# A change to a kernel

A Trainium2 kernel in raw Bass. Each change is traced through the code before it is run; then its result is given, and at the end why.

## The inputs

From the reference program:

~~~python
D_MODEL = 1024
BATCH = 1
SEQ = 128
DEPTH = 2
DEC_BATCH = 1
DEC_SEQ = 512
PAST_LEN = 128
GRID_W = 64
H_A = 4
DK_A = 128
DV_A = 128
CONV_K = 3
CHUNK = 64
H_B = 4
DQK_B = 64
DV_B = 2 * DQK_B
H_C = 8
NOPE_C = 128
ROPE_C = 64
V_C = 128
Q_LORA = 384
KV_LORA = 256
D_FF = 2816
N_EXPERTS = 8
TOP_K = 2
D_FF_EXPERT = 1408
ROPE_BASE = 10000.0
Q_BLOCK = 128
EPS = 1e-6
EVEN_IN_SIZES = (H_A * DK_A, H_A * DK_A, H_A * DV_A, H_A * DV_A, H_A, H_A, H_A, H_A,
                 H_B * 2 * DQK_B, H_B * 2 * DQK_B, H_B * DV_B)
EVEN_IN = sum(EVEN_IN_SIZES)
ODD_IN = Q_LORA + KV_LORA + ROPE_C
kernel_name = 'hybrid_deltanet_diffattn_mla_dit_step'
f32 = jnp.float32
~~~

The reference program's inputs, by name, type and shape:

~~~text
x_prompt: float32 [1, 128, 1024]
x_sample: float32 [1, 512, 1024]
state_delta: float32 [1, 1, 2, 4, 128, 128]
cache_diff_k: float32 [1, 1, 4, 128, 128]
cache_diff_v: float32 [1, 1, 4, 128, 128]
cache_mla_ckv: float32 [1, 1, 128, 256]
cache_mla_krope: float32 [1, 1, 128, 64]
c: float32 [1, 1024]
c_ctx: float32 [1024]
mod_w: float32 [2, 1024, 6144]
mod_b: float32 [2, 6144]
norm_mix: float32 [2, 1024]
norm_ffn: float32 [2, 1024]
final_norm: float32 [1024]
ev_w_in: float32 [1, 1024, 3600]
ev_conv_w: float32 [1, 3, 1536]
ev_a_log: float32 [1, 2, 4]
ev_dt_bias: float32 [1, 2, 4]
ev_onorm: float32 [1, 128]
ev_lambda: float32 [1, 4, 64]
ev_subln: float32 [1, 128]
ev_w_out: float32 [1, 1024, 1024]
ffn_w_gu: float32 [1, 1024, 5632]
ffn_w_down: float32 [1, 2816, 1024]
od_w_in: float32 [1, 1024, 704]
od_q_norm: float32 [1, 384]
od_kv_norm: float32 [1, 256]
od_w_uq: float32 [1, 384, 1536]
od_w_ukv: float32 [1, 256, 2048]
od_w_out: float32 [1, 1024, 1024]
moe_router: float32 [1, 1024, 8]
moe_w_gu: float32 [1, 8, 1024, 2816]
moe_w_down: float32 [1, 8, 1408, 1024]
~~~

## The kernel

This version passes the check below. Parts that the changes do not touch are left out, as marked.

~~~python
from contextlib import ExitStack
import numpy as np
import concourse.bass as bass
from concourse import mybir
ALU = mybir.AluOpType
ACT = mybir.ActivationFunctionType
AX = mybir.AxisListType
F32 = mybir.dt.float32
U32 = mybir.dt.uint32
I32 = mybir.dt.int32
F32R = mybir.dt.float32r
P = 128
D = 1024
KD = D // P
# ... lines 15 to 17 left out
T = SEQ + DEC_SEQ
NT = T // P
HT = T // 2
# ... lines 21 to 24 left out
ROPE = 64
FC = 2816 // P
NE = 8
EC = 1408 // P
WS = 5
WB = 2048
# ... lines 31 to 47 left out
assert C_ROT - C_NEG == WB
# ... lines 49 to 51 left out
class Ring:
    def __init__(self, slots):
        self.slots, self.used, self.stages = slots, [0] * slots, {}
    def plan(self, stage, each, turns=1):
# ... lines 56 to 58 left out
    def use(self, stage, j, turn=0):
        before, per, _, _ = self.stages[stage]
        s = j % self.slots
        return s, turn * per[s] + before[s] + j // self.slots
class Steps:
    def __init__(self, eng, sem):
        self.eng, self.sem, self.n, self.off = eng, sem, 0, 0
    def did(self, ins):
        ins.then_inc(self.sem, 1)
        self.n += 1
    def sync(self):
        self.eng.wait_ge(self.sem, self.n + self.off)
# ... lines 71 to 96 left out
def program(nc, I, O):
    with ExitStack() as ctx:
        def sb(name, shape, dt=F32):
            return ctx.enter_context(nc.sbuf_tensor(name, shape, dt))
        def sem(name):
            return ctx.enter_context(nc.semaphore(name))
        with ExitStack() as plain:
            cst = plain.enter_context(nc.sbuf_tensor("cst", [P, CST], F32))
            wring = plain.enter_context(nc.sbuf_tensor("wring", [P, WS, WB], F32))
            hT = plain.enter_context(nc.sbuf_tensor("hT", [P, KD, T], F32))
# ... lines 107 to 109 left out
        wring_x = sb("wring_x", [P, WS, WB], F32R)
        hT_x, tmp_x = sb("hT_x", [P, KD * T], F32R), sb("tmp_x", [P, KD * T], F32R)
        arena_x = sb("arena_x", [P, 25600 - 1024], F32R)
        wslot = [wring[:, s, :] for s in range(WS)] + [cst[:, C_NEG:C_ROT]]
        wslot_x = [wring_x[:, s, :] for s in range(WS)] + [cst_x[:, C_NEG:C_ROT]]
# ... lines 115 to 137 left out
        def pair(slot, n=HT):
            return ps[:, slot, :].rearrange("p (b n) -> p b n", b=2)[:, :, 0:n]
# ... lines 140 to 147 left out
        def exact(base, *shape):
            names = "abc"[:len(shape)]
            return arena_x[:, base:base + int(np.prod(shape))].rearrange(
                f"p ({' '.join(names)}) -> p {' '.join(names)}", **dict(zip(names, shape)))
# ... lines 152 to 168 left out
        Sst = [hT[:, :, :].rearrange("p k t -> p (k t)")[:, i * 1024:(i + 1) * 1024] for i in range(2)]
# ... lines 170 to 176 left out
        mrow = hT[:, 3, P:T]
        fh = [v.rearrange("p (k t) -> p k t", k=KD) for v in (tmp_x[:, :], hT_x[:, :])]
        actT = chunks(0, FC, T)
        hhi, hlo = exact(0, NT, D), exact(5120, NT, D)
        whi = [exact(10240, 3, WB)[:, s, :] for s in range(3)] + [exact(0, 3, WB)[:, s, :] for s in range(3)]
        ahi, alo = exact(16384, EC, IT), exact(19200, EC, IT)
        sel = exact(22016, NT, IT)
        hrow = [tmp[:, t * D:(t + 1) * D] for t in range(4)] + [arena[:, 23296:24320]]
        yrow = [tmp[:, h * 1024:(h + 1) * 1024].rearrange("p (m n) -> p m n", m=2) for h in range(2)]
        xt = tmp[:, 2048:4096].rearrange("p (m c) -> p m c", m=2)
        yg = chunks(0, 2 * NT, D)
        xg = hT_x[:, 0:4096].rearrange("p (q r n) -> p q r n", q=4, r=2)
        act_x = exact(0, FC, T)
        act_lead = ([fh[i][:, k, :] for i in range(2) for k in range(KD)] + [exact(21504, 4, T)[:, k, :] for k in range(4)]
                    + [exact(FC * T, 2, T)[:, k, :] for k in range(2)])
# ... lines 192 to 197 stand in the diff
        pC = tmp[:, 0:2 * T].rearrange("p (b t) -> p b t", b=2)
        aC = tmp[:, 2 * T:4 * T].rearrange("p (b t) -> p b t", b=2)
        qraw = tmp[:, 4 * T:6 * T].rearrange("p (b t) -> p b t", b=2)
        g_, beta, gcum, glast, eg, ed, el = (dsm[:, i, :, :, :] for i in range(7))
        w_full = [sem(f"w_full{s}") for s in range(WS + 1)]
        ps_full = [sem(f"ps_full{s}") for s in range(4)]
        ps_free = [sem(f"ps_free{s}") for s in range(4)]
        end_full = [sem(f"end_full{s}") for s in range(4)]
        end_free = [sem(f"end_free{s}") for s in range(4)]
        act_step = sem("act_step")
        dve_step = sem("dve_step")
        consts_in, x_in, caches_in, mla_caches_in, state_in = (
            sem(n) for n in ("consts_in", "x_in", "caches_in", "mla_caches_in", "state_in"))
        csilu_ready, crow_ready, lam_ready, modA_ready = (
            sem(n) for n in ("csilu_ready", "crow_ready", "lam_ready", "modA_ready"))
        sq_ready, hs_ready, h_ready = (sem(n) for n in ("sq_ready", "hs_ready", "h_ready"))
        conv_ready, qkv_ready, cn_sq, cn_out = (sem(n) for n in ("conv_ready", "qkv_ready", "cn_sq", "cn_out"))
        gate_in, gate_e, gate_l, g_ready = (sem(n) for n in ("gate_in", "gate_e", "gate_l", "g_ready"))
        decay_in, decay_out = sem("decay_in"), sem("decay_out")
        x_init, eb_ready, diag_ready, xt_ready, pool_step = (
            sem(n) for n in ("x_init", "eb_ready", "diag_ready", "xt_ready", "pool_step"))
        z_out, z_in, x_ready, x_out, xc_in = ([sem(f"{n}{d}") for d in range(2)]
                                              for n in ("z_out", "z_in", "x_ready", "x_out", "xc_in"))
        cm_ready = [sem(f"cm_ready{lv}") for lv in (5, 6)]
        mx_ready, a_ready = sem("mx_ready"), sem("a_ready")
        gb_ready, e_in, e_out, c_ready, dt_ready = (
            sem(n) for n in ("gb_ready", "e_in", "e_out", "c_ready", "dt_ready"))
        s_zero, r_ready, vd_ready = sem("s_zero"), sem("r_ready"), sem("vd_ready")
        os_ready, od_ready, on_ready = sem("os_ready"), sem("od_ready"), sem("on_ready")
        top_ready, top_exp = sem("top_ready"), sem("top_exp")
        hhi_ready, oh_ready, items_ready, sel_ready, silu_ready = (
            sem(n) for n in ("hhi_ready", "oh_ready", "items_ready", "sel_ready", "silu_ready"))
        hrow_ready, slot_ready, rows_dma, y_rows_out, rows_back, x_rows_in, xhi_ready, w_used = (
            sem(n) for n in ("hrow_ready", "slot_ready", "rows_dma", "y_rows_out", "rows_back", "x_rows_in", "xhi_ready", "w_used"))
        yg_in = [sem(f"yg_in{t}") for t in range(NT)]
        ya_ready, yc_ready, fsq_ready, out_ready = (
# ... lines 234 to 239 stand in the diff
        kv_out, state_out, mla_out, y_out = (sem(n) for n in ("kv_out", "state_out", "mla_out", "y_out"))
        astep = Steps(nc.scalar, act_step)
        R = Ring(4)
        plan_b, plan_c = attention_plan(H, 2), attention_plan(HC, 1)
        rope_order = [("P", 0)] + [x for c in range(1, 8) for x in (("P", c), ("R", c - 1))] + [("R", 7)]
        uq_order = [("P", 0)] + [x for c in range(1, 4) for x in (("P", c), ("R", c - 1))] + [("R", 3)]
# ... lines 246 to 265 left out
        for stage, each, turns in (
                ("lam", 2, 1), ("mod", 4, MOD_FIRST // 2), ("norm0", 1, 1), ("qkv", 12, 1), ("z", 4, 1), ("gat", 1, 1),
# ... lines 268 to 278 left out
        def slot_use(stage, j, turn=0):
            if stage in R_end.stages:
                return *R_end.use(stage, j, turn), end_full, end_free
            return *R.use(stage, j, turn), ps_full, ps_free
        def filled(last, stage, j, turn=0):
            s, _, written, _ = slot_use(stage, j, turn)
            last.then_inc(written[s], 1)
        def freed(last, stage, j, turn=0):
            s, _, _, free = slot_use(stage, j, turn)
            last.then_inc(free[s], 1)
        def take(stage, j, turn=0):
            s, n, _, free = slot_use(stage, j, turn)
            if not (isinstance(n, int) and n == 0):
                nc.tensor.wait_ge(free[s], n)
            return s
        def full(eng, stage, j, turn=0):
            s, n, written, _ = slot_use(stage, j, turn)
            eng.wait_ge(written[s], n + 1)
            return s
        def done(eng, stage, j, turn=0):
            s, n, _, free = slot_use(stage, j, turn)
            eng.wait_ge(free[s], n + 1)
        loads = {
            "mod": (I["w_mod"][0:MOD_FIRST], WB, 2, MOD_FIRST // 2, lambda j: ("mod", j)),
            "qkv": (I["w_ev"][0:6], WB, 6, 1, lambda j: ("qkv", 2 * j + 1)),
            "z": (I["w_ev"][6:8], WB, 2, 1, lambda j: ("z", 2 * j + 1)),
            "gat": (I["w_evg"], KD * 16, 1, 1, lambda j: ("gat", 0)),
            "qk": (I["w_ev"][8:12], WB, 4, 1, lambda j: ("qk", rope_order.index(("P", 2 * j + 1)))),
            "vb": (I["w_ev"][12:14], WB, 2, 1, lambda j: ("vb", NT - 1)),
            "mod2": (I["w_mod"][MOD_FIRST:MODS], WB, MODS - MOD_FIRST, 1,
                     lambda j: ("tri", TRI.index(("mA", j))) if j < MOD_SCAN else
                     ("scan", STEP.index(("mA", j))) if j < MOD_END else ("omod", OMOD.index(("mA", j)))),
            "eo": (I["w_eo"], WB, 2, 2, lambda j: ("eo", 2 * j + 1)),
            "fgu": (I["w_gu"], WB, FC, 1, lambda j: ("fgu", 2 * j + 1)),
            "fdn": (I["w_dn"], LK * P, 4, 4, lambda j: ("fdn", j // 2)),
            "oi": (I["w_oi"], WB, 3, 1, lambda j: ("oi", 2 * j + 1)),
            "uqn": (I["w_uq"][0:2], 1536, 2, 1, lambda j: ("uqn", 4 * j + 3)),
            "uqr": (I["w_uq"][2:3], 1536, 1, 1, lambda j: ("uqr", uq_order.index(("P", 3)))),
            "kn": (I["w_ukv"][0:1], WB, 1, 1, lambda j: ("kn", HC - 1)),
            "vv": (I["w_ukv"][1:2], WB, 1, 1, lambda j: ("vv", NT)),
            "oo": (I["w_oo"], WB, 2, 2, lambda j: ("oo", 2 * j + 1)),
            "rt": (I["w_rt"], 64, 1, 1, lambda j: ("rt", 0)),
            "moe": (None, WB, EC + 6, ITEMS, None),
# ... lines 322 to 324 left out
        place = {what: i for i, what in enumerate(order)}
        def wuse(stage, j, turn=0):
            if stage != "moe":
                i = place[stage, j, turn]
                return i % WS, i // WS
            s = j % (WS + 1)
            before = (len(order) - s + WS - 1) // WS if s < WS else 0
            per = (EC + 6 - s + WS) // (WS + 1)
            return s, turn * per + before + j // (WS + 1)
        def block(stage, j, turn=0):
            s, n = wuse(stage, j, turn)
            nc.tensor.wait_ge(w_full[s], 16 * (n + 1))
            return wring[:, s, :]
        def load(sync, stage, j, turn=0, expert=0):
            dram, size, each, _, _ = loads[stage]
            s, n = wuse(stage, j, turn)
# ... lines 341 to 355 left out
            sync.dma_start(wslot[s][:, 0:size], src.rearrange("a p n -> p (a n)")).then_inc(w_full[s], 16)
# ... lines 357 to 395 left out
        def load_moe(sync, j, turn, expert):
            s, n = wuse("moe", j, turn)
# ... lines 398 to 406 left out
            if j < EC:
                src, size = I["w_mgu"][bass.ds(expert * EC + j, 1), :, :], WB
            else:
                half, part = (j - EC) // 3, (j - EC) % 3
                size = wsize(j)
                src = I["w_mdn"][bass.ds(expert * 2 + half, 1), :, part * WB:part * WB + size]
            sync.dma_start(wslot[s][:, 0:size], src.rearrange("a p n -> p (a n)")).then_inc(w_full[s], 16)
# ... lines 414 to 437 left out
        def store_y(sync, half, turn):
            done(sync, "moe", ITEM.index(f"dn{half}"), turn)
            sync.dma_start(
                rows_dram[bass.ds(turn * IT, IT), half * 512:(half + 1) * 512].rearrange("(m p) c -> p m c", p=P),
                yrow[half]).then_inc(y_rows_out, 16)
        def expert_of(sync, item):
            return sync.value_load(item_expert[0:1, bass.ds(item, 1)], min_val=0, max_val=NE - 1)
        def mm(out, lhsT, rhs, first, last):
            return nc.tensor.matmul(out, lhsT, rhs, start=first, stop=last)
        def pe_linear(stage, j, turn, weights, source, n=HT, h_base=None):
            s = take(stage, j, turn)
            out = pair(s, n)
            nk = len(weights)
            for half in range(2):
                for k in range(nk):
                    if half == 0 and h_base is not None:
                        nc.tensor.wait_ge(h_ready, h_base + k + 1)
                    last = mm(out[:, half, :], weights[k], source(k, half * n, half * n + n), k == 0, k == nk - 1)
            last.then_inc(ps_full[s], 1)
            return s
        def pe_first(stage, chunks_, h_base):
            weights, slots = [cols(block(stage, c // 2), KD, 256, c % 2) for c in range(chunks_)], []
            for k in range(KD):
                nc.tensor.wait_ge(h_ready, h_base + k + 1)
                for c in range(chunks_):
                    if k == 0:
                        slots.append(take(stage, c))
                    for half in range(2):
                        last = mm(pair(slots[c])[:, half, :], weights[c][k], from_h(k, half * HT, half * HT + HT),
# ... lines 467 to 469 left out
        def from_h(k, a, b):
            return hT[:, k, a:b]
        def cols(w, nk, width, c):
            return [w[:, k * width + c * P:k * width + (c + 1) * P] for k in range(nk)]
        def pe_lam():
            nc.tensor.wait_ge(consts_in, 16 * 4)
            nc.tensor.wait_ge(lam_ready, 1)
            for i in range(2):
                s = take("lam", i)
                mm(ps[:, s, 0:1], cst[0:64, C_ONE:C_ONE + P], lam_pr[:, i:i + 1], True, True).then_inc(ps_full[s], 1)
        def pe_mod_rows(w, s):
            for r in range(2):
                for g in range(4):
                    k = 4 * r + g
                    last = mm(ps[32 * g:32 * g + 32, s, 0:256], crow[:, k * 32:(k + 1) * 32],
                              w[:, k * 256:(k + 1) * 256], r == 0, r == 1)
            return last
        def pe_mod_cols(buf, s):
            for j in range(2):
                last = mm(ps[:, s, 2 * j:2 * j + 2], mrow[:, buf * 256 + j * P:buf * 256 + (j + 1) * P],
# ... lines 490 to 496 left out
        def pe_mod():
            nc.tensor.wait_ge(crow_ready, 1)
            for i in range(MOD_FIRST // 2):
                for j in range(2):
                    w, s = block("mod", j, i), take("mod", j, i)
                    filled(pe_mod_rows(w, s), "mod", j, i)
                for j in range(2):
                    done(nc.tensor, "mod", j, i)
                    s = take("mod", 2 + j, i)
                    filled(pe_mod_cols(j, s), "mod", 2 + j, i)
# ... lines 507 to 529 left out
        def act_norm(act, n, x_done, meanwhile=lambda: None):
# ... lines 531 to 535 left out
            astep.then(nc.scalar.activation(rstd[:, :].rearrange("p (b n) -> p b n", b=2), pair(s), ACT.Ln,
                                            bias=eps, scale=1.0 / D))
            freed(nc.scalar.activation(rstd[:, :], rstd[:, :], ACT.Exp, scale=-0.5), f"norm{n}", 0)
            if n < 4:
                m = (0, 3, 6, 9)[n]
                act.wait_ge(modA_ready, n + 1)
                for k in range(KD):
                    act.wait_ge(hs_ready, 8 * n + k + 1)
                    if n == 1:
                        for a, b, c in SEGS:
                            nc.scalar.activation(fh[0][:, k, a:b], hT[:, k, a:b], ACT.Identity,
                                                 bias=modcol[:, m * 16 + 2 * k + c:m * 16 + 2 * k + c + 1])
                    for a, b, c in SEGS:
                        last = nc.scalar.activation(hT[:, k, a:b], hT[:, k, a:b], ACT.Identity,
                                                    bias=modcol[:, m * 16 + 2 * k + c:m * 16 + 2 * k + c + 1])
                    last.then_inc(h_ready, 1)
        def pe_norm(n):
            s = take(f"norm{n}", 0)
            for k in range(KD):
                nc.tensor.wait_ge(sq_ready, 8 * n + k + 1)
                for half in range(2):
                    last = nc.tensor.matmul(pair(s)[:, half, :], ones, tc[:, k, half * HT:(half + 1) * HT],
                                            start=(k == 0), stop=(k == KD - 1))
            filled(last, f"norm{n}", 0)
        def dve_norm(dve, st, n):
# ... lines 561 to 563 left out
            for k in range(KD):
                for a, b, c in (SEGS if n < 4 else ((0, T, 0),)):
                    A = modA[:, n, k, c:c + 1] if n < 4 else wsm[:, S_NORM + 32 + k:S_NORM + 33 + k]
                    last = nc.vector.scalar_tensor_tensor(hT[:, k, a:b], xc[:, k, a:b], A, rstd[:, a:b],
# ... lines 568 to 575 left out
        def act_colnorm(act, stage, groups, base, scale, squared=False):
# ... lines 577 to 579 left out
            for four in range(0, len(groups), 4):
                gs = range(four, min(four + 4, len(groups)))
                for g in gs:
                    s = full(act, stage, g)
                    last = nc.scalar.activation(tc[:, first[g], :].rearrange("p (b n) -> p b n", b=2), pair(s), ACT.Ln,
# ... lines 585 to 587 left out
                for g in gs:
                    s, _ = R.use(stage, g)
                    nc.scalar.activation(tc[:, first[g], :], tc[:, first[g], :], ACT.Exp, scale=-0.5
                                         ).then_inc(ps_free[s], 1)
        def pe_colnorm(stage, groups, base):
            i = 0
            for g, group in enumerate(groups):
                s = take(stage, g)
                nc.tensor.wait_ge(cn_sq, base + i + len(group))
                for half in range(2):
                    for c in range(len(group)):
                        last = mm(pair(s)[:, half, :], ones, tc[:, i + c, half * HT:(half + 1) * HT],
# ... lines 600 to 602 left out
        def dve_colnorm(dve, st, stage, groups):
            i = 0
            for g, group in enumerate(groups):
                done(dve, stage, g)
                for src, dst, w in group:
                    last = nc.vector.scalar_tensor_tensor(dst, src, w, tc[:, i, :], ALU.mult, ALU.mult)
                last.then_inc(cn_out, 1)
                i += len(group)
        l2_groups = [[(qkvT[:, c, :], qkvT[:, c, :], P ** -0.5 if c < H else 1.0)] for c in range(8)]
        obn_groups = [[(hT[:, H + h, :], hT[:, H + h, :], wsm[:, S_SUBLN:S_SUBLN + 1])] for h in range(H)]
        mla_groups = [[(cq[:, c, :], cq[:, c, :], wsm[:, S_QN + c:S_QN + c + 1]) for c in range(3)],
# ... lines 614 to 627 stand in the diff
                    last = mm(ps[:, s, t * 16:(t + 1) * 16], hT[:, k, t * P:(t + 1) * P], w[:, k * 16:(k + 1) * 16],
                              k == 0, k == KD - 1)
            last.then_inc(ps_full[s], 1)
            for j, (what, c) in enumerate(rope_order):
                if what == "P":
                    if c % 2 == 0:
                        w = block("qk", c // 2)
                    pe_linear("qk", j, 0, cols(w, KD, 256, c % 2), from_h)
                else:
                    done(nc.tensor, "qk", rope_order.index(("P", c)))
                    s = take("qk", j)
                    mm(ps[:, s, 0:DEC_SEQ], rot, qkraw[:, c % 2, SEQ:T], True, True).then_inc(ps_full[s], 1)
            pe_colnorm("l2", l2_groups, 0)
            w = [block("vb", 0), block("vb", 1)]
            for t in range(NT):
                s = take("vb", t)
                for b in range(2):
                    for k in range(KD):
# ... lines 646 to 653 stand in the diff
                nc.scalar.activation(raw[:, 2 + HT:2 + T], ps[:, s, 512:512 + HT], ACT.Copy).then_inc(ps_free[s], 1)
                act.wait_ge(conv_ready, c + 1)
                nc.scalar.activation(qkvT[:, c, 0:SEQ], cv[:, 0:SEQ], ACT.Silu)
                nc.scalar.activation(qkvT[:, c, SEQ:T], cv[:, SEQ + 1:T + 1], ACT.Silu).then_inc(qkv_ready, 1)
            for c in range(4):
                s = full(act, "z", c)
                nc.scalar.activation(zT[:, c, :].rearrange("p (b n) -> p b n", b=2), pair(s), ACT.Silu
# ... lines 661 to 673 left out
            for c in range(8):
                j = rope_order.index(("P", c))
                if c >= 2:
                    done(act, "qk", rope_order.index(("R", c - 2)))
                s = full(act, "qk", j)
                nc.scalar.activation(qkraw[:, c % 2, :].rearrange("p (b n) -> p b n", b=2), pair(s), ACT.Copy,
                                     scale=64 ** -0.5 if c < H else 1.0).then_inc(ps_free[s], 1)
        def dve_rope(st, raw_in, dst, s, prompt=True):
            nc.vector.tensor_copy(dst[:, 0:SEQ], raw_in[:, 0:SEQ])
            nc.vector.tensor_tensor(dst[:, SEQ:T], raw_in[:, SEQ:T], cos, ALU.mult)
# ... lines 684 to 690 stand in the diff
                cw = wsm[:, S_CONV + 3 * c:S_CONV + 3 * c + 3]
                st.then(nc.vector.tensor_scalar(cv, raw[:, 0:641], cw[:, 0:1], None, ALU.mult))
                st.then(nc.vector.scalar_tensor_tensor(cv, raw[:, 1:642], cw[:, 1:2], cv, ALU.mult, ALU.add))
                nc.vector.scalar_tensor_tensor(cv, raw[:, 2:643], cw[:, 2:3], cv, ALU.mult, ALU.add
                                               ).then_inc(conv_ready, 1)
            s = full(dve, "gat", 0)
            nc.vector.tensor_copy(gates_sb[:, :], ps[:, s, 0:80]).then_inc(ps_free[s], 1)
# ... lines 698 to 726 left out
        def attention(heads, streams, stage, order, scores, values, probs, turned, item_base, stat):
            items = attention_items(heads)
            at = {x: j for j, x in enumerate(order)}
# ... lines 730 to 732 left out
            def pe():
                for j, (what, i, st_) in enumerate(order):
                    h, t = items[i]
                    blocks = (0,) if t == 0 else tuple(range(1, NT + 1))
                    if what == "scores":
                        s = take(stage, j)
                        if t == 0:
                            terms = scores(h, t, st_, 0, P)
                            for n, (q, k) in enumerate(terms):
                                last = mm(ps[:, s, 0:P], q, k, n == 0, n == len(terms) - 1)
                        else:
                            for half in range(2):
                                terms = scores(h, t, st_, P + half * HT, P + (half + 1) * HT)
                                for n, (q, k) in enumerate(terms):
                                    last = mm(pair(s)[:, half, :], q, k, n == 0, n == len(terms) - 1)
# ... lines 748 to 753 left out
                    else:
                        done(nc.tensor, stage, at[("turn", i, 0)])
                        s = take(stage, j)
                        for n, b in enumerate(blocks):
                            last = mm(ps[:, s, 0:P], values(h, b), turned(i)[:, n * P:(n + 1) * P],
                                      n == 0, n == len(blocks) - 1)
                    last.then_inc(ps_full[s], 1)
            def view(i, ap, s):
                if items[i][1] == 0:
                    return ps[:, s, 0:P], ap[:, 0:P]
                return pair(s), ap.rearrange("p (b n) -> p b n", b=2)
            def dve(eng, st):
                for i in range(len(items) + 2):
# ... lines 767 to 788 left out
                    if i >= 2:
                        h, t = items[i - 2]
                        s = full(eng, stage, at[("values", i - 2, 0)])
                        nc.vector.tensor_copy(hT[:, stat + h, t * P:(t + 1) * P], ps[:, s, 0:P]
                                              ).then_inc(ps_free[s], 1)
            def act(eng):
                for i in range(len(items) + 1):
                    if i < len(items):
                        for st_ in range(streams):
                            eng.wait_ge(mx_ready, (item_base * 2 if streams == 1 else 0) + i * streams + st_ + 1)
                            s, _ = R.use(stage, at[("scores", i, st_)])
# ... lines 800 to 802 left out
                    if i >= 1:
                        s = full(eng, stage, at[("turn", i - 1, 0)])
                        w = P if items[i - 1][1] == 0 else T
                        nc.scalar.activation(turned(i - 1)[:, 0:w], ps[:, s, 0:w], ACT.Copy).then_inc(ps_free[s], 1)
# ... lines 807 to 829 left out
        def pool_delta(pool):
# ... lines 831 to 864 left out
            for t in range(NT):
                for n, lv in enumerate((5, 6)):
# ... lines 867 to 874 left out
        def substitute(eng, st, d):
            order = "p (r c) -> p r c" if d else "p (c r) -> p r c"
            L, X = (ap.rearrange(order, r=B32) for ap in (zin[d], xin[d]))
            for k in range(B32 - 1):
# ... lines 879 to 882 left out
                last = eng.tensor_tensor(X[:, k + 1:B32, 0:n], X[:, k + 1:B32, 0:n], part, ALU.subtract)
# ... lines 884 to 887 left out
        def pe_delta():
# ... lines 889 to 891 left out
            for d in range(2):
                mm(ps[:, s, d * 20:d * 20 + 20], tri[d], g_[:, d, :, :].rearrange("p t h -> p (t h)"), True, True)
            mm(ps[:, s, 40:80], ones, g_.rearrange("p d t h -> p (d t h)"), True, True).then_inc(ps_full[s], 1)
            def decay_rows(t):
                nc.tensor.wait_ge(gb_ready, t + 1)
                s = take("tri", prod("grow", t))
                for i in range(2 * H):
                    last = mm(ps[:, s, i * P:(i + 1) * P], gb[:, i * P:(i + 1) * P], tri[i // H], True, True)
                last.then_inc(ps_full[s], 1)
            decay_rows(0)
            for t in range(NT):
# ... lines 903 to 912 left out
                for h in range(H):
                    mm(ps[:, s, h * P:(h + 1) * P], qkvT[:, H + h, a:b], qkvT[:, H + h, a:b], True, True)
                for h in range(H):
                    last = mm(ps[:, s, 512 + h * P:512 + (h + 1) * P], qkvT[:, H + h, a:b], qkvT[:, h, a:b], True, True)
# ... lines 917 to 927 left out
            for t in range(NT):
                XT = XTs[t % 2]
                done(nc.tensor, "tri", prod("turn", t))
                for n, lv in enumerate((5, 6)):
                    for d in range(2):
# ... lines 933 to 936 left out
                        for out, r in zip(bank(s), heads_of(d)):
                            last = mm(out, dC[n][:, r], dD[:, r], True, True)
# ... lines 939 to 941 left out
                    for d in range(2):
# ... lines 943 to 946 left out
                        for out, r in zip(bank(s), heads_of(d)):
                            last = mm(out, dT1[:, r], XT[:, r], True, True)
                        last.then_inc(ps_full[s], 1)
                        if lv == 5:
                            s = take("tri", prod("X", t, 5, d))
                            for out, r in zip(bank(s), heads_of(d)):
                                last = mm(out, XT[:, r], dT1[:, r], True, True)
# ... lines 954 to 961 left out
        def pe_mod_a(stage, j, b):
            if b == 0:
                nc.tensor.wait_ge(crow_ready, 2)
            w, s = block("mod2", b), take(stage, j)
# ... lines 966 to 979 left out
        def act_delta(act):
# ... lines 981 to 990 left out
            for t in range(NT):
                s = full(act, "tri", prod("tok", t))
                nc.scalar.activation(tok[:, t, :], ps[:, s, :], ACT.Copy).then_inc(ps_free[s], 1)
# ... lines 994 to 1018 left out
        def act_turned(act, t):
            s = full(act, "tri", prod("turn", t))
            nc.scalar.activation(dD, ps[:, s, :], ACT.Copy).then_inc(ps_free[s], 1)
        def dve_delta(dve, st):
# ... lines 1023 to 1026 left out
            nc.vector.tensor_tensor(ed, glast, gcum, ALU.subtract).then_inc(decay_in, 1)
# ... lines 1028 to 1067 left out
            for t in range(NT):
                XT = XTs[t % 2]
                for d in range(2):
# ... lines 1071 to 1074 left out
                    nc.vector.tensor_tensor(dD[:, c], dD[:, c], ps[:, s, 0:512], ALU.subtract).then_inc(ps_free[s], 1)
                    dve.wait_ge(xt_ready, 2 * t + d + 1)
                    nc.vector.tensor_tensor(XT[:, c], XT[:, c], ps[:, sx, 0:512], ALU.subtract).then_inc(ps_free[sx], 1)
                if t + 1 < NT:
                    widen(dve, t + 1)
                for d in range(2):
# ... lines 1081 to 1083 left out
                    nc.vector.tensor_tensor(DTs[:, t, c], XT[:, c], ps[:, sx, 0:512], ALU.subtract).then_inc(ps_free[sx], 1)
# ... lines 1085 to 1240 left out
        def pe_ffn():
            slots = []
            nc.tensor.wait_ge(fhi_ready, 2)
            for k in range(KD + 2):
                for n, kk, ready in ((0, k, (h_ready, 8 + k + 1)), (1, k - 2, (hlo_ready, k - 1))):
                    if not 0 <= kk < KD:
                        continue
                    nc.tensor.wait_ge(*ready)
# ... lines 1249 to 1291 left out
        def act_fhi(act, j):
            s, n = wuse("fgu", j)
            act.wait_ge(w_full[s], 16 * (n + 1))
            if j >= 3:
                full(act, "fgu", 2 * (j - 3) + 1)
            nc.scalar.activation(fhi[:, j % 3, :], wring[:, s, :], ACT.Copy).then_inc(fhi_ready, 1)
        def dve_flo(dve, j):
            dve.wait_ge(fhi_ready, j + 1)
            s = wuse("fgu", j)[0]
            nc.vector.tensor_tensor(wring_x[:, s, :], wring[:, s, :], fhi[:, j % 3, :].bitcast(F32), ALU.subtract).then_inc(flo_ready, 1)
# ... lines 1302 to 1305 left out
        def act_early_lead(act, k):
            done(act, "fgu", 2 * k + 1)
            nc.scalar.activation(act_lead[k], actT[:, k, :], ACT.Copy).then_inc(lead_ready, 1)
        def act_lead_parts(act):
# ... lines 1310 to 1313 left out
            for k in LEADS[4:]:
                nc.scalar.activation(act_lead[k], actT[:, k, :], ACT.Copy).then_inc(lead_ready, 1)
        def write_left(eng, ks, ready):
            for k in ks:
                eng.wait_ge(lead_ready, LEADS.index(k) + 1)
                eng.tensor_tensor(act_x[:, k, :], actT[:, k, :], act_lead[k].bitcast(F32), ALU.subtract
                                  ).then_inc(ready, 1)
        def act_dhi(act, b, turn):
            s, n = wuse("fdn", b, turn)
            act.wait_ge(w_full[s], 16 * (n + 1))
            if turn:
                full(act, "fdn", b // 2, turn - 1)
            nc.scalar.activation(dhi[:, b, :], wslot[s][:, 0:LK * P], ACT.Copy).then_inc(dhi_ready, 1)
        def dve_dlo(dve, b, turn):
            dve.wait_ge(dhi_ready, turn * 4 + dplace(b, turn))
            s = wuse("fdn", b, turn)[0]
            nc.vector.tensor_tensor(wslot_x[s][:, 0:LK * P], wslot[s][:, 0:LK * P], dhi[:, b, :].bitcast(F32),
                                    ALU.subtract).then_inc(dlo_ready, 1)
# ... lines 1332 to 1351 left out
        def pool_hlo(pool):
            for k in range(KD):
                pool.wait_ge(h_ready, 8 + k + 1)
# ... lines 1355 to 1368 left out
        def pe_odd_in():
# ... lines 1370 to 1376 left out
            mm(ps[:, s, 0:DEC_SEQ], rot, krraw[:, SEQ:T], True, True).then_inc(ps_full[s], 1)
        def pe_odd_qkv():
# ... lines 1379 to 1386 left out
            for j, (what, c) in enumerate(uq_order):
                if what == "P":
                    pe_linear("uqr", j, 0, cols(w, 3, 512, c), from_cq)
                else:
                    done(nc.tensor, "uqr", uq_order.index(("P", c)))
                    s = take("uqr", j)
                    mm(ps[:, s, 0:DEC_SEQ], rot, qraw[:, c % 2, SEQ:T], True, True).then_inc(ps_full[s], 1)
# ... lines 1394 to 1460 left out
        def pe_router():
            nc.tensor.wait_ge(h_ready, 32)
# ... lines 1463 to 1481 left out
        def dve_router(dve, st):
# ... lines 1483 to 1492 left out
            nc.vector.tensor_tensor(tw, top[:, :, 1], top[:, :, 0], ALU.subtract).then_inc(top_ready, 1)
# ... lines 1494 to 1548 left out
        def act_whi(act, b, i):
            s, n = wuse("moe", b, i)
            act.wait_ge(w_full[s], 16 * (n + 1))
# ... lines 1552 to 1559 left out
            nc.scalar.activation(whi[b % 6][:, 0:wsize(b)], wslot[s][:, 0:wsize(b)], ACT.Copy).then_inc(whi_ready, 1)
        def write_wlo(eng, b, i, ready):
            eng.wait_ge(whi_ready, i * (EC + 6) + (b + 1))
            s, size = wuse("moe", b, i)[0], wsize(b)
            eng.tensor_tensor(wslot_x[s][:, 0:size], wslot[s][:, 0:size], whi[b % 6][:, 0:size].bitcast(F32), ALU.subtract
                              ).then_inc(ready, 1)
# ... lines 1566 to 1586 left out
        def act_gathered(act, stage, j, q, turn):
            s = full(act, stage, j, turn)
            nc.scalar.activation(xg[:, q, :, :].rearrange("p r n -> p (r n)"), ps[:, s, :], ACT.Copy
                                 ).then_inc(ps_free[s], 1)
        def pe_item(i, tiles):
# ... lines 1592 to 1599 left out
            for j in range(EC):
                w, s = pe_whi(j, i), take("moe", at(f"gu{j}"), i)
                for m in range(tiles):
                    for k in range(KD):
                        for part in range(2):
                            mm(ps[:, s, m * 512:m * 512 + 256], xpart(part, k)[:, m * P:(m + 1) * P],
                               w[:, k * 256:(k + 1) * 256], k + part == 0, False)
                w = pe_wlo(j, i)
                for m in range(tiles):
                    for k in range(KD):
                        last = mm(ps[:, s, m * 512:m * 512 + 256], xpart(0, k)[:, m * P:(m + 1) * P],
# ... lines 1611 to 1615 left out
            for half in range(2):
                if half == 1:
                    pe_turn_x(i)
                s = take("moe", at(f"dn{half}"), i)
                for b in range(3):
                    blk, ks = EC + 3 * half + b, range(4 * b, min(4 * b + 4, EC))
                    if half == 0:
                        done(nc.tensor, "moe", at(f"tr{ks[-1]}"), i)
                    w = pe_whi(blk, i)
                    for k in ks:
                        for m in range(tiles):
                            for a in (ahi, alo):
                                mm(ps[:, s, m * 512:(m + 1) * 512], a[:, k, m * P:(m + 1) * P],
                                   w[:, (k % 4) * 512:(k % 4 + 1) * 512], k == 0 and a is ahi, False)
                    w = pe_wlo(blk, i)
                    for k in ks:
                        for m in range(tiles):
                            last = mm(ps[:, s, m * 512:(m + 1) * 512], ahi[:, k, m * P:(m + 1) * P],
                                      w[:, (k % 4) * 512:(k % 4 + 1) * 512], False, k == EC - 1)
                    if half == 0 and b == 0:
                        turned(EC - 1)
                    if half == 1 and b < 2:
# ... lines 1638 to 1662 left out
        def act_moe(act):
            at = ITEM.index
            act.wait_ge(mla_out, 32)
            for t in range(NT):
                s = full(act, "ht", t)
                nc.scalar.activation(hhi[:, t, :], ps[:, s, :], ACT.Copy).then_inc(hhi_ready, 1)
# ... lines 1669 to 1674 left out
            with act.Fori(0, ITEMS) as i:
                with act.If(i < n):
                    for j in range(EC):
# ... lines 1678 to 1682 left out
                        nc.scalar.activation(sgE[:, j % 2, :, :], pair(s, P), ACT.Silu).then_inc(silu_ready, 1)
# ... lines 1684 to 1697 left out
        def act_xhi(act, q, i):
            s = full(act, "moe", ITEM.index(f"xt{q}"), i)
            nc.scalar.activation(xg[:, q, 0, :], ps[:, s, 0:2 * IT], ACT.Copy).then_inc(xhi_ready, 1)
        def dve_xlo(dve, q, i):
            dve.wait_ge(xhi_ready, i * 4 + (q + 1))
            s, _ = R.use("moe", ITEM.index(f"xt{q}"), i)
            nc.vector.tensor_tensor(xg[:, q, 1, :], ps[:, s, 0:2 * IT], xg[:, q, 0, :].bitcast(F32), ALU.subtract
                                    ).then_inc(ps_free[s], 1)
        def act_ahi(act, j, i):
            s = full(act, "moe", ITEM.index(f"tr{j}"), i)
            nc.scalar.activation(ahi[:, j, :], ps[:, s, 0:IT], ACT.Copy).then_inc(ahi_ready, 1)
        def dve_alo(dve, j, i):
            dve.wait_ge(ahi_ready, i * EC + (j + 1))
            s, _ = R.use("moe", ITEM.index(f"tr{j}"), i)
            nc.vector.tensor_tensor(alo[:, j, :], ps[:, s, 0:IT], ahi[:, j, :].bitcast(F32), ALU.subtract
# ... lines 1713 to 1726 left out
        def pool_moe(pool):
# ... lines 1728 to 1733 left out
            nc.gpsimd.tensor_tensor(att[:, 12:13], eps, eps, ALU.subtract).then_inc(rows_back, 1)
# ... lines 1735 to 1740 left out
        def dve_y(dve, half, i):
            s = full(dve, "moe", ITEM.index(f"dn{half}"), i)
            dve.wait_ge(rows_dma, 16 * 2 * NT)
            dve.wait_ge(y_rows_out, i * 32 + 16)
            nc.vector.tensor_copy(yrow[half], ps[:, s, :].rearrange("p (m n) -> p m n", m=2)).then_inc(ps_free[s], 1)
        def dve_moe(dve):
            at = ITEM.index
            n = items_of(dve)
            with dve.Fori(0, ITEMS) as i:
                with dve.If(i < n):
                    for j in range(EC):
# ... lines 1752 to 1758 left out
                        s, _ = R.use("moe", at(f"gu{j}"), i)
# ... lines 1760 to 1777 left out
        def act_fin(act):
            at = FIN.index
            def weigh(t):
                act.wait_ge(yg_in[t], 32)
                nc.scalar.activation(yg[:, 2 * t, :], yg[:, 2 * t, :], ACT.Copy, scale=tokw[:, 0, t:t + 1]
# ... lines 1783 to 1796 left out
        def pe_fin():
            for what in FIN:
# ... lines 1799 to 1803 left out
                else:
                    nc.tensor.wait_ge(fsq_ready, t + 1)
                    for k in range(KD):
                        last = mm(ps[:, s, 0:P], ones, fsq[t % 2][:, k, :], k == 0, k == KD - 1)
                filled(last, "fin", FIN.index(what))
        def dve_fin(dve):
# ... lines 1810 to 1814 left out
            def scale_out(t):
                done(dve, "fin", at(f"fn{t}"))
                for k in range(KD):
                    last = nc.vector.scalar_tensor_tensor(hT[:, k, tile(t)], xc[:, k, tile(t)],
# ... lines 1819 to 1838 left out
        def sync_fin(sync):
            y = O["y"].rearrange("p (k t) -> p k t", k=KD)
            for t in range(NT):
                sync.wait_ge(out_ready, t + 1)
                sync.dma_start(y[:, :, tile(t)], hT[:, :, tile(t)]).then_inc(y_out, 16)
# ... lines 1844 to 1846 left out
        def _(sync):
# ... lines 1848 to 1852 left out
                if stage == "moe":
                    load_items(sync)
                else:
                    load_stage(sync, stage)
                if stage == "mod":
                    sync.dma_start(xT[:, :], I["x"]).then_inc(x_in, 16)
# ... lines 1859 to 1864 stand in the diff
            pool.dma_start(O["dk"], kT[:, :, 0:SEQ]).then_inc(kv_out, 16)
            done(pool, "vb", 0)
            pool.dma_start(O["dv"], vB[:, 0, :]).then_inc(kv_out, 16)
            pool_delta(pool)
            done(pool, "scan", step(0, 4))
            pool.dma_start(O["state"], Sst[0]).then_inc(state_out, 16)
# ... lines 1871 to 1918 left out
        def _(dve):
# ... lines 1920 to 1930 left out
            st.then(nc.vector.tensor_tensor(neglam[:, :], lam_e[:, 1:2], lam_e[:, 0:1], ALU.subtract))
# ... lines 1932 to 1990 left out
def kernel(**inputs):
# ... lines 1992 to 2006 left out
    before = (i[:, None] <= i[None, :]).astype(_np.float64)
# ... lines 2008 to 2023 left out
    half = ROPE // 2
    inv = (_np.float32(10000.0) ** (-_np.arange(0, half, 2, dtype=_np.float32) / _np.float32(half))).astype(_np.float32)
# ... lines 2026 to 2072 left out
    I = {n[3:]: nc.dram_tensor(n, a.shape, F32, kind="ExternalInput").ap() for n, a in arrays.items()}
# ... lines 2074 to 2085 left out
~~~

## The check

Each version is built for the chip and then run in the instruction-level simulator with its race detector on. The run must end, and the outputs must be finite and agree with the reference within bounds. A version can fail by a data race, a semaphore race, a deadlock, NaN or inf, wrong values, a read of memory that it has not written, or a refusal by the build. The simulator fills memory that was never written with NaN and refuses most reads of bytes that still belong to an earlier tile.

## Change 1, to the kernel above

~~~diff
--- before.py
+++ after.py
@@ -192,6 +192,8 @@
         dhi = exact((FC + 2) * T, 4, LK * P)
         sg = arena[:, FC * T:(FC + 2) * T].rearrange("p (b t) -> p b t", b=2)
         fhi = exact((FC + 2) * T, 3, WB)
+        h_hi, h_lo = fh[0], exact(10240, KD, T)
+        ehi = [exact(15872, 3, WB)[:, s, :] for s in range(3)]
         qn, qr, kn, vC = chunks(0, HC, T), chunks(5120, 4, T), chunks(7680, HC, TK), chunks(13824, NT + 1, 1024)
         krT, ckv, cq = arena[:, 19968:19968 + TK], chunks(20736, 2, TK), chunks(22272, 3, T)
         krraw = arena[:, 24192:24192 + T]
@@ -234,6 +236,8 @@
             sem(n) for n in ("ya_ready", "yc_ready", "fsq_ready", "out_ready"))
         dhi_ready, dlo_ready, lead_ready, left_ready, left_pool_ready = (
             sem(n) for n in ("dhi_ready", "dlo_ready", "lead_ready", "left_ready", "left_pool_ready"))
+        ex_hi_ready, ex_lo_ready, ehi_ready, elo_ready = (
+            sem(n) for n in ("ex_hi_ready", "ex_lo_ready", "ehi_ready", "elo_ready"))
         hlo_ready, fhi_ready, flo_ready = sem("hlo_ready"), sem("fhi_ready"), sem("flo_ready")
         ahi_ready = sem("ahi_ready")
         whi_ready, wlo_ready, wlo_pool_ready = sem("whi_ready"), sem("wlo_ready"), sem("wlo_pool_ready")
@@ -614,14 +618,21 @@
                       [(ckv[:, c, 0:T], ckv[:, c, 0:T], wsm[:, S_KVN + c:S_KVN + c + 1]) for c in range(2)]]
         def pe_even_in():
             pe_first("qkv", 4, 0)
-            for c in range(4, 12):
-                if c % 2 == 0:
-                    w = block("qkv", c // 2)
-                pe_linear("qkv", c, 0, cols(w, KD, 256, c % 2), from_h)
-            for c in range(4):
-                if c % 2 == 0:
-                    w = block("z", c // 2)
-                pe_linear("z", c, 0, cols(w, KD, 256, c % 2), from_h)
+            for n in range(2, EX):
+                for u in range(2):
+                    stage, c = ex_chunk(n, u)
+                    s = take(stage, c)
+                    for prod, (w, h, ready) in enumerate(((ehi[n % 3], h_hi, ehi_ready), (ehi[n % 3], h_lo, ehi_ready),
+                                                          (wring_x[:, ex_slot(n), :], h_hi, elo_ready))):
+                        if u == 0:
+                            nc.tensor.wait_ge(ready, n - 1)
+                        for k in range(KD):
+                            if n == 2 and u == 0 and prod < 2:
+                                nc.tensor.wait_ge(ex_lo_ready if prod else ex_hi_ready, k + 1)
+                            for half in range(2):
+                                last = mm(pair(s)[:, half, :], w[:, k * 256 + u * P:k * 256 + (u + 1) * P],
+                                          h[:, k, half * HT:(half + 1) * HT], prod + k == 0, prod == 2 and k == KD - 1)
+                    filled(last, stage, c)
             w, s = block("gat", 0), take("gat", 0)
             for t in range(NT):
                 for k in range(KD):
@@ -646,8 +657,36 @@
                         last = mm(ps[:, s, b * 256:(b + 1) * 256], hT[:, k, t * P:(t + 1) * P],
                                   w[b][:, k * 256:(k + 1) * 256], k == 0, k == KD - 1)
                 last.then_inc(ps_full[s], 1)
+        EX = 8
+        def ex_chunk(n, u):
+            return ("qkv", 2 * n + u) if n < 6 else ("z", 2 * (n - 6) + u)
+        def ex_slot(n):
+            return wuse("qkv", n)[0] if n < 6 else wuse("z", n - 6)[0]
+        def act_ehi(act, n):
+            s, use = wuse("qkv", n) if n < 6 else wuse("z", n - 6)
+            act.wait_ge(w_full[s], 16 * (use + 1))
+            if n >= 5:
+                full(act, *ex_chunk(n - 3, 1))
+            nc.scalar.activation(ehi[n % 3], wring[:, s, :], ACT.Copy).then_inc(ehi_ready, 1)
+        def dve_elo(dve, n):
+            dve.wait_ge(ehi_ready, n - 1)
+            s = ex_slot(n)
+            nc.vector.tensor_tensor(wring_x[:, s, :], wring[:, s, :], ehi[n % 3].bitcast(F32), ALU.subtract
+                                    ).then_inc(elo_ready, 1)
+        def pool_ex_lo(pool):
+            for k in range(KD):
+                pool.wait_ge(ex_hi_ready, k + 1)
+                nc.gpsimd.tensor_tensor(h_lo[:, k, :], hT[:, k, :], h_hi[:, k, :].bitcast(F32), ALU.subtract
+                                        ).then_inc(ex_lo_ready, 1)
         def act_even_in(act):
+            for k in range(KD):
+                act.wait_ge(h_ready, k + 1)
+                nc.scalar.activation(h_hi[:, k, :], hT[:, k, :], ACT.Copy).then_inc(ex_hi_ready, 1)
+            act_ehi(act, 2)
+            act_ehi(act, 3)
             for c in range(12):
+                if c % 2 == 0 and 4 <= c // 2 + 3 < EX:
+                    act_ehi(act, c // 2 + 3)
                 s = full(act, "qkv", c)
                 nc.scalar.activation(raw[:, 1:1 + SEQ], ps[:, s, 0:SEQ], ACT.Copy)
                 nc.scalar.activation(raw[:, 2 + SEQ:2 + HT], ps[:, s, SEQ:HT], ACT.Copy)
@@ -684,7 +723,11 @@
             st.then(nc.vector.tensor_tensor(rtmp, ps[:, s, 0:DEC_SEQ], sin, ALU.mult))
             nc.vector.tensor_tensor(dst[:, SEQ:T], dst[:, SEQ:T], rtmp, ALU.add).then_inc(ps_free[s], 1)
         def dve_even_in(dve, st):
+            dve_elo(dve, 2)
+            dve_elo(dve, 3)
             for c in range(12):
+                if c % 2 == 0 and 4 <= c // 2 + 3 < EX:
+                    dve_elo(dve, c // 2 + 3)
                 done(dve, "qkv", c)
                 if c:
                     dve.wait_ge(qkv_ready, c)
@@ -1859,6 +1902,8 @@
             sync_fin(sync)
         @block_.gpsimd
         def _(pool):
+            pool_ex_lo(pool)
+            full(pool, "z", 3)
             pool.dma_start(kT[:, :, T:TK], I["ck"]).then_inc(caches_in, 16)
             pool.dma_start(vB[:, NT, :], I["cv"]).then_inc(caches_in, 16)
             done(pool, "qk", 15)
~~~

### Trace

1. Hunks, in order.
   - Views: `h_hi = fh[0]` (all of `tmp_x`, columns 0..5119), `h_lo` (arena_x 10240..15359), and three `ehi` buffers (15872..22015).
   - Four new semaphores.
   - `pe_even_in`: qkv chunks 4..11 and z chunks 0..3 become three F32R products. They no longer call `block` or read `hT`.
   - New helpers: `EX = 8`, `ex_chunk`, `ex_slot`, `act_ehi`, `dve_elo`, `pool_ex_lo`.
   - `act_even_in` gains eight `h_hi` copies and the `ehi` copies.
   - `dve_even_in` gains the `elo` subtractions, in place in `wring_x`.
   - The Pool block starts with `pool_ex_lo` and a wait on z chunk 3. The cache DMAs into `kT` and `vB` move behind them.

2. Bounds and types. `h_lo` ends at 10240 + 5120 = 15360. `ehi` ends at 15872 + 3·2048 = 22016. `arena_x` has 25600 − 1024 = 24576 columns, so both fit and they are disjoint. `ehi`, `h_hi`, `h_lo` and `wring_x` are all F32R, so both operands of each matmul agree. The moving width is HT = 320 and fits one 512-column bank. The Pool subtraction has three SBUF operands, which suits an engine without PSUM access.

3. Chunk coverage. For n = 2, `ex_chunk` gives qkv 4 and 5; for n = 5, qkv 10 and 11; for n = 6, z 0 and 1; for n = 7, z 2 and 3. Each block is 2048 = 8·256 columns, and the slice `k * 256 + u * P` matches the old `cols(w, KD, 256, c % 2)`. No chunk is lost or repeated.

4. Accumulation. Does interleaving halves disturb a group? `pair(s)` places half 0 at column 0 and half 1 at column 512 of the slot, which are two banks. Start is true only for prod 0, k 0, and stop only for prod 2, k 7, once per half. The Trainium skill's PSUM page says a first matmul clears bits in its own bank only, so neither half disturbs the other. The sum is hi·hi + hi·lo + lo·hi; only lo·lo is dropped.

5. Counts. `act_ehi` runs for n = 2, 3 before the loop, then at c = 2, 4, 6, 8 for n = 4, 5, 6, 7. At c = 0 the value is 3 and is rejected; at c = 10 it is 8 and is rejected. `ehi_ready` therefore reaches n − 1 with block n: 1 for block 2, 6 for block 7. DVE uses the same order, so `elo_ready` is also n − 1. PE waits for n − 1 on both.

6. Is an `ehi` buffer overwritten early? Indices n % 3 are 2, 0, 1, 2, 0, 1. Block 4 is the first user of buffer 1. Block 5 waits `full(act, "qkv", 5)`, block 6 waits for qkv 7, block 7 for qkv 9. Each such fill comes after the third product, which needed `elo_ready`, so both the PE and DVE reads of the old buffer are over. The overwrite is ordered.

7. Weight slots. Act waits `w_full[s] >= 16 * (use + 1)`. DVE waits `ehi_ready`, then rewrites the slot in place, and PE waits `elo_ready`. The next load of the slot is gated by `("qkv", 2 * j + 1)` or `("z", 2 * j + 1)`, filled by PE after its last read. PE dropped its own `w_full` wait for these blocks but inherits it through Act. The same chain orders a later increment of `w_full` after Act's wait.

8. Can the engines block each other? PE chunks 0..3 fill the four PSUM slots from `hT` alone. Act finishes its norm, copies `h_hi`, makes blocks 2 and 3, then drains c = 0, 1. DVE does `elo` 2 and 3 and then convolves.
   - c = 2: Act needs only the load of qkv 4.
   - c = 4: Act waits for PE chunk 5. It needs the slot of chunk 1, freed earlier, and block 2. The load of qkv 5 reuses the slot of qkv 0, released by chunk 1.
   - c = 6: chunk 7 needs the slot of chunk 3, freed at c = 3.
   - c = 8: chunk 9 needs chunk 5 drained and block 4, both earlier. The load of z 1 reuses the slot of qkv 2, released by chunk 5.
   
   DVE at c = 2, 4, 6, 8 waits for an `ehi` that Act makes at the start of the same c, and Act needs only conv c − 1 to get there. No cycle forms.

9. `h_hi` and `h_lo` production. Act waits `h_ready` k + 1, whose increments came from its own earlier norm. Pool waits `ex_hi_ready` k + 1 and reads `hT` and `h_hi`. PE waits `ex_hi_ready` for product 0 and `ex_lo_ready` for product 1, all eight during n = 2, u = 0. Every byte is written before its first read, and Pool's reads of `hT` end before any later rewrite that follows PE.

10. Does `h_hi` land on `tc` squares still in use? Norm 0's matmul reads `tc`. Act reaches `h_ready` only after reading that PSUM result, which follows every `sq_ready`, so those accesses are over. For the next writers of `tmp`: DVE leaves its loop through `full(dve, "gat", 0)`, filled after z 3; Act leaves the z loop after z 3; Pool has `full(pool, "z", 3)`. All later users follow the last `h_hi` read.

11. Do `raw`, `cv`, `qkvT` or `zT` overlap the new views? Their placement lines are left out. `qkvT` (12·640) and `zT` (4·640) total 10240, exactly where `h_lo` starts. The `raw` pads are not written in the printed qkv loop, and norm squares cover all of `tmp`, which suggests `raw` lies elsewhere. This is an indication only; nothing printed shows an overlap.

12. Cache loads. If `kT` or `vB` share the arena range of `h_lo` or `ehi`, the early DMA would collide. `full(pool, "z", 3)` puts both after the last PE read of these buffers, and the last `elo` read precedes that fill. Rope writes to `kT` come from DVE after `gat`. Pool has no printed work behind this wait that another engine needs before z 3, and consumers of the caches keep `caches_in`. The delay closes without a cycle.

13. Names. `prod` is a loop variable local to `pe_even_in`, which calls no function of that name. `EX` and the helpers exist by the time the engine blocks run.

14. Weighing: the counts, buffer reuse, slot release and progress all close. The riskiest new access is `h_lo`/`ehi` in arena space later used by `kT` and `vB`, closed by `full(pool, "z", 3)` and `full(dve, "gat", 0)`. The remaining doubt is the unseen placement of `raw` and `cv`. The forecast is a pass.

Verdict before the run: it passes the check (chance of passing: 80 in 100).

### Result

The version passed the check. It also gave the right result on a Trainium2 chip.

## Why change 1 passed

A near version failed with a data race:

~~~text
RaceCondition: Single-core race (core 0)
READ(hT) without proper synchronization with prior op WRITE(hT) which is Activation instruction #14, but this READ is only synchronized with Activation instructions through #13.
Prior Instruction I-1118 : ACT Activation wait:S[hs_ready]>=1 out=[dt.float32@hT_set:[[5120, 128], [1, 128]]] in=[dt.float32@hT_set:[[5120, 128], [1, 128]], dt.float32@modcol_set:[[192, 128], [1, 1]], 1, 0] func=ActivationFunctionType.Identity 
Current Instruction I-1141 : ACT Activation out=[dt.float32r@tmp_x_set:[[5120, 128], [1, 640]]] in=[dt.float32@hT_set:[[5120, 128], [1, 640]], 0, 1, 0] func=ActivationFunctionType.Copy  update:S[ex_hi_ready]++1
~~~

From that version to this one:

~~~diff
--- before.py
+++ after.py
@@ -681,4 +681,5 @@
         def act_even_in(act):
             for k in range(KD):
+                act.wait_ge(h_ready, k + 1)
                 nc.scalar.activation(h_hi[:, k, :], hT[:, k, :], ACT.Copy).then_inc(ex_hi_ready, 1)
             act_ehi(act, 2)
~~~

The easiest break is the new `h_hi` copy. In `act_norm` the Activation engine itself writes `hT[:, k, a:b]`, the last segment of each k incrementing `h_ready`; `act_even_in` then reads `hT[:, k, :]` on the same engine. `act.wait_ge(h_ready, k + 1)` ties each copy to completion of that write.

The near version lacks this one line. Its message names both sides: Activation I-1118, writing 128 columns of `hT` after `S[hs_ready]>=1`, and Activation I-1141, reading 640 columns into `tmp_x` and incrementing `ex_hi_ready`. The read was synchronised only through instruction #13, while the write is #14.

The rule, from the message, is that program order on the Activation engine does not make a write visible to a later read. The VectorE page of the Trainium skill agrees: it reports stale same-engine reads without a semaphore, including a ScalarE accumulator case, and says AWS's compiler also wants a semaphore. This exact copy without the wait on a chip: not run.

The other risks close too. `ehi[n % 3]` is refilled only after `full(act, *ex_chunk(n - 3, 1))`, Pool's and PE's reads wait on `ex_hi_ready`, `ex_lo_ready`, `ehi_ready` and `elo_ready`, and `full(pool, "z", 3)` holds back the cache DMAs. The version also gave the right result on the chip.

The trace in hindsight. The forecast was right. Step 9 decided it: it pairs the `hT` read with `h_ready` k + 1 and says the increments came from Act's "own earlier norm", though it does not spell out why a wait on the engine's own work is needed. Step 14 ranks `h_lo`/`ehi` as riskiest, while the near run shows the `h_hi` copy breaks once its wait goes. The recount agrees: `h_lo` ends at 15360, `ehi` at 22016, and `ehi_ready` runs 1 to 6. Step 11 rested on left-out placement of `raw` and `cv`, and step 12 on that of `kT` and `vB`; the pass leaves no sign of a conflict there.

To carry over. When a change adds a read of a buffer that the same ScalarE queue has just written, look for a semaphore wait on that write's completion, since program order alone is not accepted.
